# A change to a kernel

A Trainium2 kernel in Tile. Each change is traced through the code before it is run; then its result is given, and at the end why.

## The inputs

From the reference program:

~~~python
D_MODEL = 2048
BATCH = 1
SEQ = 256
DEPTH = 1
MEM_LEN = 256
ATT_HEADS = 8
HEAD_DIM = 128
ATT_WIDTH = ATT_HEADS * HEAD_DIM
IDX_HEADS = 16
IDX_DIM = 64
TOPK_MAX = 256
Q_BLOCK = 128
POOL_WINDOWS = (2, 4, 8, 16)
N_POOL = len(POOL_WINDOWS)
POOL_GROUP = 128
POOL_WIDTH = N_POOL * POOL_GROUP
MEM_HEADS = 4
MEM_WIDTH = MEM_HEADS * HEAD_DIM
N_BRANCH = 3
D_FF = 5632
ALPHA = (2 * DEPTH) ** 0.25
BETA = (8 * DEPTH) ** -0.25
LN_EPS = 1e-5
SPLIT_SIZES = (ATT_WIDTH, ATT_WIDTH, ATT_WIDTH, IDX_HEADS * IDX_DIM, IDX_DIM, IDX_HEADS, POOL_WIDTH, MEM_WIDTH, N_BRANCH * D_MODEL)
SPLIT_IDX = tuple(int(v) for v in np.cumsum(SPLIT_SIZES)[:-1])
D_IN = int(sum(SPLIT_SIZES))
kernel_name = "hybrid_dsa_pool_mem_macaron_deepnorm"
f32 = jnp.float32
_drawn_inputs = setup_inputs
def setup_inputs(seed: int = 0) -> dict:
    key = jax.random.key(seed)
    ks = jax.random.split(key, 21)
    L, D = DEPTH, D_MODEL
    def n(k, shape, scale):
        return jax.random.normal(k, shape, jnp.float32) * scale
    return {
        "x": n(ks[0], (BATCH, SEQ, D), 1.0),
        "mem": n(ks[1], (BATCH, MEM_LEN, D), 1.0),
        "w_ffn1_up": n(ks[2], (L, D, 2 * D_FF), D ** -0.5),
        "w_ffn1_down": n(ks[3], (L, D_FF, D), BETA * D_FF ** -0.5),
        "ln1_g": 1.0 + n(ks[4], (L, D), 0.02),
        "ln1_b": n(ks[5], (L, D), 0.02),
        "w_in": n(ks[6], (L, D, D_IN), D ** -0.5),
        "b_gate": n(ks[7], (L, N_BRANCH * D), 0.1),
        "w_mem_kv": n(ks[8], (L, D, 2 * MEM_WIDTH), D ** -0.5),
        "w_pool": n(ks[9], (L, N_POOL, POOL_GROUP, POOL_GROUP), POOL_GROUP ** -0.5),
        "pool_scale": 1.0 + n(ks[10], (L, POOL_WIDTH), 0.02),
        "w_br_att": n(ks[11], (L, ATT_WIDTH, D), ATT_WIDTH ** -0.5),
        "w_br_pool": n(ks[12], (L, POOL_WIDTH, D), POOL_WIDTH ** -0.5),
        "w_br_mem": n(ks[13], (L, MEM_WIDTH, D), MEM_WIDTH ** -0.5),
        "w_out": n(ks[14], (L, D, D), BETA * D ** -0.5),
        "ln2_g": 1.0 + n(ks[15], (L, D), 0.02),
        "ln2_b": n(ks[16], (L, D), 0.02),
        "w_ffn2_up": n(ks[17], (L, D, 2 * D_FF), D ** -0.5),
        "w_ffn2_down": n(ks[18], (L, D_FF, D), BETA * D_FF ** -0.5),
        "ln3_g": 1.0 + n(ks[19], (L, D), 0.02),
        "ln3_b": n(ks[20], (L, D), 0.02),
    }
def setup_inputs(seed=0):
    import zlib
    import numpy as np
    out = dict(_drawn_inputs(seed))
    spreads = {}
    factors = {'b_gate': 5.65,
     'pool_scale': 166.624,
     'ln2_g': 2.717,
     'ln2_b': 2.872,
     'ln3_g': 24.785,
     'ln3_b': 24.433,
     'mem': 4.005,
     'ln1_b': 3.775,
     'w_mem_kv': 3.942,
     'w_br_mem': 3.864,
     'w_br_att': 6.968}
    for name, (base, spread) in spreads.items():
        noise = np.random.default_rng([zlib.crc32(name.encode()), seed]).standard_normal(out[name].shape)
        drawn = base * np.exp(spread * noise) if base else spread * noise
        out[name] = __import__('jax').numpy.asarray(drawn.astype(out[name].dtype))
    for name, factor in factors.items():
        out[name] = (out[name] * factor).astype(out[name].dtype)
    return out
~~~

## The kernel

This version passes the check below.

~~~python
from contextlib import ExitStack
import numpy as np
import concourse.bass as bass
import concourse.tile as tile
from concourse import mybir
from concourse._compat import with_exitstack
F32 = mybir.dt.float32
F32R = mybir.dt.float32r
AF = mybir.ActivationFunctionType
ALU = mybir.AluOpType
AX = mybir.AxisListType
PSUM = bass.MemoryType.PSUM
DRAM = bass.MemoryType.DRAM
P = 128
SEQ = 256
D_MODEL = 2048
D_FF = 5632
KD = D_MODEL // P
KF = D_FF // P
NFF = D_FF // 512
ND = D_MODEL // 512
ATT_HEADS = 8
IDX_HEADS = 16
MEM_HEADS = 4
TOPK = 64
WINDOWS = (2, 4, 8, 16)
ALPHA = 2.0 ** 0.25
EPS = 1e-5
SCALE = P ** -0.5
BIG = 1e38
TAKEN = -3e38
W_CHUNKS = dict(q=(0, 1), k=(2, 3), v=(4, 5), qi=(6, 7), u=(8,), qm=(9,))
GL0 = 10
class Layer:
    def __init__(self, ctx, tc):
        self.tc, self.nc = tc, tc.nc
        pool = lambda name, **kw: ctx.enter_context(tc.tile_pool(name=name, bufs=1, **kw))
        self.sb = pool("sb")
        self.ps = pool("ps", space=PSUM)
        self.dram = pool("dram", space=DRAM)
        self.n = 0
    def tile(self, tag, shape, dt=F32, bufs=1):
        self.n += 1
        return self.sb.tile(shape, dt, name=f"{tag}_{self.n}", tag=tag, bufs=bufs)
    def page(self, dt=F32, tag="pg"):
        return self.tile(tag, [P, 1024], dt, 27 if tag == "pg" else 6)
    def pages(self, n, dt=F32R, tags=()):
        return [self.page(dt, tags[i] if i < len(tags) else "pg") for i in range(n)]
    def tmp(self, shape=(P, 512), dt=F32):
        return self.tile("tmp", list(shape), dt, 4)
    def acc(self):
        self.n += 1
        return self.ps.tile([P, 512], F32, name=f"acc_{self.n}", tag="acc", bufs=4)
    def tr(self):
        self.n += 1
        return self.ps.tile([P, 512], F32, name=f"tr_{self.n}", tag="tr", bufs=4)
    def split(self, h, l, src):
        self.nc.scalar.copy(h, src)
        self.nc.vector.tensor_sub(l, src, h.bitcast(F32))
    def split_scaled(self, h, l, src, scale):
        self.nc.scalar.activation(h, src, AF.Copy, scale=scale)
        self.nc.vector.scalar_tensor_tensor(l, src, scale, h.bitcast(F32), op0=ALU.mult, op1=ALU.subtract)
    def raw(self, shape=(P, 4, 512)):
        return self.tile("raw", list(shape), F32, 3)
    def load_w(self, src):
        raw = self.raw()
        self.nc.sync.dma_start(raw, src)
        out = []
        for i in range(2):
            h = self.tile("wh", [P, 2, 512], F32R, 4)
            l = self.tile("wl", [P, 2, 512], F32R, 4)
            self.split(h, l, raw[:, 2 * i:2 * i + 2, :])
            out.append((h, l))
        return out
    def gemm(self, act, w, groups, tail=0):
        nc = self.nc
        accs = [self.acc(), self.acc()]
        kts = 4 * groups
        def step(tt, kt, wh, wl):
            ah, al = act(kt, tt)
            for i, (a, b) in enumerate(((ah, wh), (ah, wl), (al, wh))):
                nc.tensor.matmul(accs[tt], lhsT=a, rhs=b, start=kt == 0 and i == 0, stop=kt == kts - 1 and i == 2)
        held = []
        for g in range(groups):
            ws = self.load_w(w[g])
            parts = [(4 * g + kk, ws[kk // 2][0][:, kk % 2, :], ws[kk // 2][1][:, kk % 2, :]) for kk in range(4)]
            if g >= groups - tail:
                held += parts
                continue
            for part in parts:
                for tt in range(2):
                    step(tt, *part)
        for tt in range(2):
            for part in held:
                step(tt, *part)
        return accs
    def act_pages(self, hp, lp):
        def act(kt, tt):
            s = slice((kt % 4) * 256 + tt * P, (kt % 4) * 256 + tt * P + P)
            return hp[kt // 4][:, s], lp[kt // 4][:, s]
        return act
    def transpose4(self, src):
        t = self.tr()
        for i in range(4):
            self.nc.tensor.transpose(t[:, i * P:(i + 1) * P], src[:, i * P:(i + 1) * P], self.ident)
        return t
    @staticmethod
    def part(page, tt):
        return page.rearrange("p (k t) -> p k t", k=4)[:, :, tt * P:(tt + 1) * P]
    def to_feature(self, src, hpage, lpage, tt, scale=None):
        t = self.transpose4(src).rearrange("p (k t) -> p k t", k=4)
        h, l = self.part(hpage, tt), self.part(lpage, tt)
        if scale is None:
            self.split(h, l, t)
        else:
            self.split_scaled(h, l, t, scale)
    def load_split_T(self, src, hp, lp):
        for i in range(2):
            raw = self.raw((P, 2, 1024))
            self.nc.sync.dma_start(raw, src[:, 8 * i:8 * i + 8, :].rearrange("p (a k) t -> p a (k t)", a=2))
            for j in range(2):
                self.split(hp[2 * i + j], lp[2 * i + j], raw[:, j, :])
    def ffn(self, xh, xl, w_up, w_down, resid, g, b, finish, before_last=None):
        nc = self.nc
        act = self.act_pages(xh, xl)
        hh, hl = [], []
        for j in range(NFF):
            a = self.gemm(act, w_up[j], 4)
            u = self.gemm(act, w_up[NFF + j], 4)
            ph, pl = self.page(F32R), self.page(F32R)
            for tt in range(2):
                t = self.tmp()
                nc.scalar.activation(t, a[tt], AF.Tanh, scale=0.5)
                nc.vector.scalar_tensor_tensor(t, t, 1.0, a[tt], op0=ALU.add, op1=ALU.mult)
                nc.vector.scalar_tensor_tensor(t, t, 0.25, u[tt], op0=ALU.mult, op1=ALU.mult)
                self.to_feature(t, ph, pl, tt)
            hh.append(ph)
            hl.append(pl)
        self.project_norm(self.act_pages(hh, hl), w_down, KF // 4, resid, g, b, finish, before_last)
    def project_norm(self, act, w, groups, resid, g, b, finish, before_last=None):
        nc = self.nc
        z = [self.page(tag="gt") for _ in range(ND)]
        gb = [self.page(tag="gt" if i < 2 else "pg") for i in range(ND)]
        stats = [self.tile("stats", [P, ND, 6], F32, 2) for _ in range(2)]
        for n in range(ND):
            s = slice(512 * n, 512 * n + 512)
            for tt in range(2):
                nc.gpsimd.dma_start(z[n][:, 512 * tt:512 * tt + 512], resid[tt * P:(tt + 1) * P, s])
            for i, v in enumerate((g, b)):
                nc.gpsimd.dma_start(gb[n][:, 512 * i:512 * i + 512],
                                    bass.AP(tensor=v.tensor, offset=v.offset + 512 * n, ap=[[0, P], [1, 512]]))
        for n in range(ND):
            if n == ND - 1 and before_last is not None:
                before_last()
            accs = self.gemm(act, w[n], groups, tail=2 if n == ND - 1 else 0)
            for tt in range(2):
                zz = z[n][:, 512 * tt:512 * tt + 512]
                nc.vector.scalar_tensor_tensor(zz, zz, ALPHA, accs[tt], op0=ALU.mult, op1=ALU.add)
                nc.vector.bn_stats(stats[tt][:, n, :], zz)
        sink = finish()
        for tt in range(2):
            with self.tc.high_priority():
                mv = self.tile("mv", [P, 8], F32, 2)
                nc.vector.bn_aggr(mv[:, 0:2], stats[tt])
                nc.vector.tensor_scalar(mv[:, 2:3], mv[:, 1:2], EPS, None, op0=ALU.add)
                nc.gpsimd.tensor_tensor(mv[:, 3:4], mv[:, 2:3], self.mhalf, op=ALU.pow)
                nc.vector.scalar_tensor_tensor(mv[:, 4:5], mv[:, 3:4], mv[:, 3:4], mv[:, 2:3],
                                               op0=ALU.mult, op1=ALU.mult)
                nc.vector.tensor_scalar(mv[:, 5:6], mv[:, 4:5], -0.5, 1.5, op0=ALU.mult, op1=ALU.add)
                nc.vector.tensor_mul(mv[:, 6:7], mv[:, 3:4], mv[:, 5:6])
                for n in range(ND):
                    zz = z[n][:, 512 * tt:512 * tt + 512]
                    nc.vector.scalar_tensor_tensor(zz, zz, mv[:, 0:1], gb[n][:, :512],
                                                   op0=ALU.subtract, op1=ALU.mult)
                    nc.vector.scalar_tensor_tensor(zz, zz, mv[:, 6:7], gb[n][:, 512:],
                                                   op0=ALU.mult, op1=ALU.add)
                    sink(tt, n, zz)
    def norm_to_feature(self, dram):
        def finish():
            hp = self.pages(ND)
            lp = self.pages(ND)
            self.out_pages = (hp, lp)
            def sink(tt, n, zz):
                self.to_feature(zz, hp[n], lp[n], tt)
                self.nc.gpsimd.dma_start(dram[tt * P:(tt + 1) * P, 512 * n:512 * n + 512], zz)
            return sink
        return finish
    def softmax(self, s, src, m):
        nc = self.nc
        st = self.tile("sm", [P, 4], F32, 4)
        nc.vector.tensor_reduce(st[:, 0:1], src, axis=AX.X, op=ALU.max, negate=True)
        nc.scalar.activation(s, src, AF.Exp, bias=st[:, 0:1], accum_out=st[:, 1:2])
        nc.vector.reciprocal(st[:, 2:3], st[:, 1:2])
        nc.vector.tensor_scalar(s, s, st[:, 2:3], None, op0=ALU.mult)
    def mm3(self, out, ah, al, bh, bl, start=True, stop=True):
        for i, (a, b) in enumerate(((ah, bh), (ah, bl), (al, bh))):
            self.nc.tensor.matmul(out, lhsT=a, rhs=b, start=start and i == 0, stop=stop and i == 2)
    def attend_heads(self, heads, qh, ql, kh, kl, vh, vl, oh, ol, base, causal, bias=None):
        nc = self.nc
        for i0 in range(0, heads, 2):
            o = self.tr()
            for i in (i0, i0 + 1):
                pt = self.tr()
                for tt in range(2):
                    m = P if causal and tt == 0 else 2 * P
                    qs = slice(i * 256 + tt * P, i * 256 + tt * P + P)
                    ks = slice(i * 256, i * 256 + m)
                    sc = self.tr()
                    self.mm3(sc[:, :m], qh[:, qs], ql[:, qs], kh[:, ks], kl[:, ks])
                    s = self.tile("s1", [P, 256], F32, 4)
                    if bias is not None:
                        dist, msel = bias
                        nc.vector.scalar_tensor_tensor(s[:, :m], dist[:, tt, :m], 2.0 ** -(base + i + 1), sc[:, :m],
                                                       op0=ALU.mult, op1=ALU.add)
                        nc.vector.tensor_tensor(s[:, :m], s[:, :m], msel[:, tt, :m], op=ALU.min)
                        self.softmax(s[:, :m], s[:, :m], m)
                    else:
                        self.softmax(s[:, :m], sc[:, :m], m)
                    for st in range(m // P):
                        c = (st * 2 + tt) * P
                        nc.tensor.transpose(pt[:, c:c + P], s[:, st * P:(st + 1) * P], self.ident)
                ph = self.tile("pt", [P, 2, 256], F32R, 2)
                pl = self.tile("pt", [P, 2, 256], F32R, 2)
                if causal:
                    for st in range(2):
                        self.split(ph[:, st, st * P:], pl[:, st, st * P:], pt[:, st * 384:st * 256 + 256])
                else:
                    self.split(ph.rearrange("p a t -> p (a t)"), pl.rearrange("p a t -> p (a t)"), pt)
                oo = o[:, (i - i0) * 256:(i - i0) * 256 + 256]
                for st in range(2):
                    t0 = P if causal and st else 0
                    vs = slice(st * 512 + i * P, st * 512 + i * P + P)
                    self.mm3(oo[:, t0:], vh[:, vs], vl[:, vs], ph[:, st, t0:], pl[:, st, t0:],
                             start=st == 0, stop=st == 1)
            c = slice(i0 * 256, i0 * 256 + 512)
            self.split(oh[:, c], ol[:, c], o)
@with_exitstack
def layer_kernel(ctx: ExitStack, tc: tile.TileContext, x, xT, memT, up1, down1, w_in, w_ki, w_wi, b_gate, w_kv, w_pool,
                 pool_scale, br_att, br_pool, br_mem, w_out, up2, down2, ln, consts, band_c, out):
    nc = tc.nc
    L = Layer(ctx, tc)
    L.ident = L.tile("ident", [P, P])
    nc.gpsimd.dma_start(L.ident, consts[:, 2048:2176])
    L.mhalf = L.tile("mhalf", [P, 1])
    nc.gpsimd.memset(L.mhalf, -0.5)
    pscale = L.tile("pscale", [P, 4])
    nc.gpsimd.dma_start(pscale, pool_scale)
    h1_d = L.dram.tile([SEQ, D_MODEL], F32, name="h1_d")
    h2_d = L.dram.tile([SEQ, D_MODEL], F32, name="h2_d")
    xh = L.pages(ND, tags=("gt",) * 3)
    xl = L.pages(ND, tags=("gt",) * 3)
    L.load_split_T(xT, xh, xl)
    mem = {}
    def load_mem():
        mem["h"], mem["l"] = L.pages(ND), L.pages(ND)
        L.load_split_T(memT, mem["h"], mem["l"])
    L.ffn(xh, xl, up1, down1, x, ln[0], ln[1], L.norm_to_feature(h1_d), load_mem)
    hh, hl = L.out_pages
    act = L.act_pages(hh, hl)
    def feature_chunk(accs, scale=None):
        ph, pl = L.page(F32R), L.page(F32R)
        for tt in range(2):
            t = L.tmp()
            if scale is None:
                nc.scalar.copy(t, accs[tt])
            else:
                nc.scalar.activation(t, accs[tt], AF.Copy, scale=scale)
            L.to_feature(t, ph, pl, tt)
        return ph, pl
    def token_chunk(accs):
        ph, pl = L.page(F32R), L.page(F32R)
        for tt in range(2):
            c = slice(512 * tt, 512 * tt + 512)
            L.split(ph[:, c], pl[:, c], accs[tt])
        return ph, pl
    mact = L.act_pages(mem["h"], mem["l"])
    km = feature_chunk(L.gemm(mact, w_kv[0], 4))
    vm = token_chunk(L.gemm(mact, w_kv[1], 4))
    def proj(name, i=0):
        return L.gemm(act, w_in[W_CHUNKS[name][i]], 4)
    dc = L.page()
    nc.gpsimd.dma_start(dc, consts[:, :1024])
    dist = dc[:, :512].rearrange("p (a s) -> p a s", a=2)
    cm = dc[:, 512:].rearrange("p (a s) -> p a s", a=2)
    kwh, kwl = L.pages(2), L.pages(2)
    raw = L.raw((P, 2, 1024))
    nc.sync.dma_start(raw, w_ki)
    for i in range(2):
        L.split(kwh[i], kwl[i], raw[:, i, :])
    rawi = L.tile("s1", [P, 256], F32, 4)
    nc.gpsimd.dma_start(rawi, w_wi)
    wih, wil = L.tile("s1", [P, 256], F32R, 4), L.tile("s1", [P, 256], F32R, 4)
    L.split(wih, wil, rawi)
    ki = L.page(F32R)
    nc.vector.memset(ki.bitcast(F32), 0.0)
    kt_ps = L.tr()
    for kt in range(KD):
        c = slice((kt % 8) * P, (kt % 8) * P + P)
        t = slice((kt % 4) * 256, (kt % 4) * 256 + 256)
        L.mm3(kt_ps[:, :256], kwh[kt // 8][:, c], kwl[kt // 8][:, c], hh[kt // 4][:, t], hl[kt // 4][:, t],
              start=kt == 0, stop=kt == KD - 1)
    for i in range(2):
        r, c = slice(64 * i, 64 * i + 64), slice(256 * i, 256 * i + 256)
        L.split(ki[r, c], ki[r, 512 + 256 * i:768 + 256 * i], kt_ps[r, :256])
    kih, kil = (ki[:, 512 * i:512 * i + 512].rearrange("p (a s) -> p a s", a=2) for i in range(2))
    wts = L.tile("wts", [P, 2, IDX_HEADS])
    for tt in range(2):
        wp = L.tr()
        for kt in range(KD):
            ah, al = act(kt, tt)
            c = slice(kt * IDX_HEADS, (kt + 1) * IDX_HEADS)
            L.mm3(wp[:, :IDX_HEADS], ah, al, wih[:, c], wil[:, c], start=kt == 0, stop=kt == KD - 1)
        nc.vector.tensor_scalar(wts[:, tt, :], wp[:, :IDX_HEADS], IDX_HEADS ** -0.5, None, op0=ALU.mult)
    sel = L.page()
    score = sel[:, :512].rearrange("p (a s) -> p a s", a=2)
    msel = sel[:, 512:].rearrange("p (a s) -> p a s", a=2)
    for ch in range(2):
        qih, qil = feature_chunk(proj("qi", ch))
        for i in range(4):
            for tt in range(2):
                m = P * (tt + 1)
                lg = L.tr()
                qs = slice(i * 256 + tt * P, i * 256 + tt * P + P)
                lgv = lg[:, :2 * m].rearrange("p (a s) -> p a s", a=2)
                L.mm3(lgv, qih[:, qs], qil[:, qs], kih[:, :, :m], kil[:, :, :m])
                rl = L.tmp()
                nc.scalar.activation(rl[:, :2 * m], lg[:, :2 * m], AF.Relu, scale=64 ** -0.5)
                for a in range(2):
                    hd = ch * 8 + i * 2 + a
                    if hd == 0:
                        nc.vector.tensor_scalar(score[:, tt, :m], rl[:, :m], wts[:, tt, 0:1], None, op0=ALU.mult)
                    else:
                        nc.vector.scalar_tensor_tensor(score[:, tt, :m], rl[:, a * m:a * m + m], wts[:, tt, hd:hd + 1],
                                                       score[:, tt, :m], op0=ALU.mult, op1=ALU.add)
    for tt in range(2):
        m = P * (tt + 1)
        work = score[:, tt, :m]
        nc.vector.tensor_tensor(work, work, cm[:, tt, :m], op=ALU.min)
        for r in range(TOPK // 8):
            m8 = L.tile("m8", [P, 8], F32, 2)
            nc.vector.max(m8, work)
            nc.vector.match_replace(work, m8, work, TAKEN)
        nc.vector.tensor_scalar(work, work, -2e38, 2 * BIG, op0=ALU.is_le, op1=ALU.mult)
        nc.vector.scalar_tensor_tensor(msel[:, tt, :m], work, -BIG, cm[:, tt, :m], op0=ALU.add, op1=ALU.min)
    qm = feature_chunk(proj("qm"), SCALE)
    mh, ml = L.page(F32R), L.page(F32R)
    L.attend_heads(MEM_HEADS, *qm, *km, *vm, mh, ml, 0, False)
    u = token_chunk(proj("u"))
    rc = L.page()
    nc.gpsimd.dma_start(rc, consts[:, 1024:2048])
    band = [L.page(F32R), L.page(F32R)]
    raw = L.raw((P, 2, 1024))
    nc.gpsimd.dma_start(raw, band_c)
    for i in range(2):
        nc.vector.tensor_copy(band[i], raw[:, i, :])
    raw = L.tmp()
    nc.gpsimd.dma_start(raw, w_pool)
    wph, wpl = L.tmp(dt=F32R), L.tmp(dt=F32R)
    L.split(wph, wpl, raw)
    ph, pl = L.page(F32R), L.page(F32R)
    for g in range(4):
        ps = L.tr()
        for st in range(2):
            for i in range(2):
                nc.tensor.matmul(ps[:, st * P:256], lhsT=u[i][:, st * 512 + g * P:st * 512 + g * P + P],
                                 rhs=band[st][:, g * 256 + st * P:g * 256 + 256],
                                 start=st == 0 and i == 0, stop=st == 1 and i == 1)
        pooled = L.tile("s1", [P, 256], F32, 4)
        nc.vector.tensor_mul(pooled, ps[:, :256], rc[:, g * 256:g * 256 + 256])
        qh, ql = L.tile("s1", [P, 256], F32R, 4), L.tile("s1", [P, 256], F32R, 4)
        L.split(qh, ql, pooled)
        mx = L.tr()
        L.mm3(mx[:, :256], wph[:, g * P:g * P + P], wpl[:, g * P:g * P + P], qh, ql)
        c = slice(g * 256, g * 256 + 256)
        L.split_scaled(ph[:, c], pl[:, c], mx[:, :256], pscale[:, g:g + 1])
    gates = {}
    def gate(c):
        for br in range(3):
            n = br * ND + c
            accs = L.gemm(act, w_in[GL0 + n], 4)
            bg = L.tmp()
            nc.gpsimd.dma_start(bg, bass.AP(tensor=b_gate.tensor, offset=b_gate.offset + 512 * n, ap=[[0, P], [1, 512]]))
            gt = gates[br, c] = L.page(tag="gt")
            for tt in range(2):
                s = gt[:, 512 * tt:512 * tt + 512]
                nc.vector.tensor_add(s, accs[tt], bg)
                nc.scalar.activation(s, s, AF.Tanh, scale=0.5)
    ah, al = L.pages(2), L.pages(2)
    def attend(hf):
        q = feature_chunk(proj("q", hf), SCALE)
        k = feature_chunk(proj("k", hf))
        v = token_chunk(proj("v", hf))
        L.attend_heads(4, *q, *k, *v, ah[hf], al[hf], 4 * hf, True, (dist, msel))
    attend(0)
    gate(0)
    attend(1)
    gate(1)
    yh, yl = [], []
    def branch(c):
        acts = ((L.act_pages(ah, al), br_att, 2), (L.act_pages([ph], [pl]), br_pool, 1),
                (L.act_pages([mh], [ml]), br_mem, 1))
        for br, (a, w, groups) in enumerate(acts):
            accs = L.gemm(a, w[c], groups)
            gt = gates[br, c]
            for tt in range(2):
                s = gt[:, 512 * tt:512 * tt + 512]
                nc.vector.scalar_tensor_tensor(s, s, 1.0, accs[tt], op0=ALU.add, op1=ALU.mult)
        yh.append(L.page(F32R))
        yl.append(L.page(F32R))
        for tt in range(2):
            g = [gates[br, c][:, 512 * tt:512 * tt + 512] for br in range(3)]
            nc.vector.tensor_add(g[0], g[0], g[1])
            nc.vector.tensor_add(g[0], g[0], g[2])
            L.to_feature(g[0], yh[c], yl[c], tt, 0.5)
    branch(0)
    gate(2)
    branch(1)
    gate(3)
    branch(2)
    branch(3)
    L.project_norm(L.act_pages(yh, yl), w_out, 4, h1_d, ln[2], ln[3], L.norm_to_feature(h2_d))
    def finish():
        def sink(tt, n, zz):
            nc.sync.dma_start(out[tt * P:(tt + 1) * P, 512 * n:512 * n + 512], zz)
        return sink
    L.ffn(*L.out_pages, up2, down2, h2_d, ln[4], ln[5], finish)
def _w(a):
    k, n = a.shape
    return np.ascontiguousarray(a.reshape(k // 512, 4, P, n // 512, 512).transpose(3, 0, 2, 1, 4))
def _t(a):
    return np.ascontiguousarray(a.T.reshape(-1, P, a.shape[0]).transpose(1, 0, 2))
def _constants():
    f = np.float32
    pos = np.arange(SEQ)
    dist = pos[None, :] - pos[:, None]
    tiles = lambda a: a.reshape(2, P, SEQ).transpose(1, 0, 2).reshape(P, 2 * SEQ)
    cnt = np.minimum(pos[None, :] + 1, np.array(WINDOWS)[:, None])
    rc = np.broadcast_to((f(1.0) / cnt.astype(f)).reshape(1, -1), (P, 4 * SEQ))
    consts = np.concatenate([tiles(dist).astype(f), tiles(np.where(dist <= 0, BIG, -BIG)).astype(f), rc,
                             np.eye(P, dtype=f)], axis=1)
    band = np.stack([((dist <= 0) & (dist > -w)).T * 1.0 for w in WINDOWS])
    band -= np.eye(SEQ)[None] * cnt[:, None, :]
    band = band.reshape(4, 2, P, SEQ).transpose(2, 1, 0, 3).reshape(P, 2, 4 * SEQ)
    return np.ascontiguousarray(consts, dtype=f), np.ascontiguousarray(band, dtype=f)
def kernel(x, mem, w_ffn1_up, w_ffn1_down, ln1_g, ln1_b, w_in, b_gate, w_mem_kv, w_pool, pool_scale, w_br_att,
           w_br_pool, w_br_mem, w_out, ln2_g, ln2_b, w_ffn2_up, w_ffn2_down, ln3_g, ln3_b):
    import concourse.bacc as bacc
    from concourse.bass_utils import run_bass_kernel_spmd
    consts, band = _constants()
    wi = np.asarray(w_in)[0]
    ki = wi[:, 4096:4160]
    rows = lambda a: np.ascontiguousarray(a.reshape(KD, P, -1).transpose(1, 0, 2))
    arrays = dict(
        x=np.ascontiguousarray(np.asarray(x)[0]),
        xT=_t(np.asarray(x)[0]),
        memT=_t(np.asarray(mem)[0]),
        up1=_w(np.asarray(w_ffn1_up)[0]),
        down1=_w(np.asarray(w_ffn1_down)[0]),
        w_in=_w(np.concatenate([wi[:, :4096], wi[:, 4176:]], axis=1)),
        w_ki=rows(np.concatenate([ki, ki], axis=1)).reshape(P, 2, 1024),
        w_wi=rows(wi[:, 4160:4176]).reshape(P, 256),
        b_gate=np.ascontiguousarray(np.asarray(b_gate)[0]),
        w_kv=_w(np.asarray(w_mem_kv)[0]),
        w_pool=np.ascontiguousarray(np.asarray(w_pool)[0].transpose(1, 0, 2)).reshape(P, 512),
        pool_scale=np.ascontiguousarray(np.asarray(pool_scale)[0].reshape(4, P).T),
        br_att=_w(np.asarray(w_br_att)[0]),
        br_pool=_w(np.asarray(w_br_pool)[0]),
        br_mem=_w(np.asarray(w_br_mem)[0]),
        w_out=_w(np.asarray(w_out)[0]),
        up2=_w(np.asarray(w_ffn2_up)[0]),
        down2=_w(np.asarray(w_ffn2_down)[0]),
    )
    for n, a in zip(("g1", "b1", "g2", "b2", "g3", "b3"), (ln1_g, ln1_b, ln2_g, ln2_b, ln3_g, ln3_b)):
        arrays[n] = np.ascontiguousarray(np.asarray(a)[0])
    arrays["consts"], arrays["band"] = consts, band
    nc = bacc.Bacc("TRN2", target_bir_lowering=False, num_devices=1)
    aps = {n: nc.dram_tensor(f"in_{n}", a.shape, mybir.dt.from_np(a.dtype), kind="ExternalInput").ap()
           for n, a in arrays.items()}
    out = nc.dram_tensor("out_0", (SEQ, D_MODEL), F32, kind="ExternalOutput").ap()
    with tile.TileContext(nc) as tc:
        layer_kernel(tc, aps["x"], aps["xT"], aps["memT"], aps["up1"], aps["down1"], aps["w_in"], aps["w_ki"],
                     aps["w_wi"], aps["b_gate"], aps["w_kv"], aps["w_pool"], aps["pool_scale"], aps["br_att"],
                     aps["br_pool"], aps["br_mem"], aps["w_out"], aps["up2"], aps["down2"],
                     [aps[n] for n in ("g1", "b1", "g2", "b2", "g3", "b3")], aps["consts"], aps["band"], out)
    r = run_bass_kernel_spmd(nc, [{f"in_{n}": a for n, a in arrays.items()}], core_ids=[0])
    return r.results[0]["out_0"].reshape(1, SEQ, D_MODEL)
~~~

## The check

Each version is built for the chip and then run in the instruction-level simulator with its race detector on. The run must end, and the outputs must be finite and agree with the reference within bounds. A version can fail by a data race, a semaphore race, a deadlock, NaN or inf, wrong values, a read of memory that it has not written, or a refusal by the build. The simulator fills memory that was never written with NaN and refuses most reads of bytes that still belong to an earlier tile. Tile gives a tile its slot at its first write; tiles of one tag take their slots in the order in which the code first writes them, while other ready work may be reordered; a deadlock over slots is found when the kernel is built.

## Change 1, to the kernel above

~~~diff
--- before.py
+++ after.py
@@ -62,17 +62,24 @@
         self.nc.vector.scalar_tensor_tensor(l, src, scale, h.bitcast(F32), op0=ALU.mult, op1=ALU.subtract)
     def raw(self, shape=(P, 4, 512)):
         return self.tile("raw", list(shape), F32, 3)
-    def load_w(self, src):
+    def load_w(self, src, paged=False, cut=False):
         raw = self.raw()
-        self.nc.sync.dma_start(raw, src)
+        if cut:
+            for i in range(2):
+                self.nc.sync.dma_start(raw[:, 2 * i:2 * i + 2, :], src[:, 2 * i:2 * i + 2, :])
+        else:
+            self.nc.sync.dma_start(raw, src)
         out = []
         for i in range(2):
-            h = self.tile("wh", [P, 2, 512], F32R, 4)
-            l = self.tile("wl", [P, 2, 512], F32R, 4)
+            if paged:
+                h, l = (self.page(F32R).rearrange("p (k n) -> p k n", k=2) for _ in range(2))
+            else:
+                h = self.tile("wh", [P, 2, 512], F32R, 4)
+                l = self.tile("wl", [P, 2, 512], F32R, 4)
             self.split(h, l, raw[:, 2 * i:2 * i + 2, :])
             out.append((h, l))
         return out
-    def gemm(self, act, w, groups, tail=0):
+    def gemm(self, act, w, groups, head=0, tail=0, before=None):
         nc = self.nc
         accs = [self.acc(), self.acc()]
         kts = 4 * groups
@@ -82,17 +89,20 @@
                 nc.tensor.matmul(accs[tt], lhsT=a, rhs=b, start=kt == 0 and i == 0, stop=kt == kts - 1 and i == 2)
         held = []
         for g in range(groups):
-            ws = self.load_w(w[g])
+            if before is not None:
+                before(g)
+            ws = self.load_w(w[g], paged=g >= groups - tail and g < groups - 2, cut=before is not None and g == 0)
             parts = [(4 * g + kk, ws[kk // 2][0][:, kk % 2, :], ws[kk // 2][1][:, kk % 2, :]) for kk in range(4)]
-            if g >= groups - tail:
-                held += parts
+            held += parts
+            if g < head - 1 or groups > g + 1 > groups - tail:
                 continue
-            for part in parts:
-                for tt in range(2):
-                    step(tt, *part)
-        for tt in range(2):
-            for part in held:
+            if g == head - 1 or g >= groups - tail:
+                order = [(tt, part) for tt in range(2) for part in held]
+            else:
+                order = [(tt, part) for part in held for tt in range(2)]
+            for tt, part in order:
                 step(tt, *part)
+            held = []
         return accs
     def act_pages(self, hp, lp):
         def act(kt, tt):
@@ -114,18 +124,19 @@
             self.split(h, l, t)
         else:
             self.split_scaled(h, l, t, scale)
-    def load_split_T(self, src, hp, lp):
-        for i in range(2):
-            raw = self.raw((P, 2, 1024))
-            self.nc.sync.dma_start(raw, src[:, 8 * i:8 * i + 8, :].rearrange("p (a k) t -> p a (k t)", a=2))
-            for j in range(2):
-                self.split(hp[2 * i + j], lp[2 * i + j], raw[:, j, :])
-    def ffn(self, xh, xl, w_up, w_down, resid, g, b, finish, before_last=None):
+    def load_split_T(self, src, hp, lp, i, cuts=1):
+        raw = self.raw((P, 1024))
+        n = 1024 // cuts
+        for j in range(cuts):
+            c = slice(j * n, j * n + n)
+            self.nc.scalar.dma_start(raw[:, c], src[:, 4 * i:4 * i + 4, :].rearrange("p k t -> p (k t)")[:, c])
+            self.split(hp[i][:, c], lp[i][:, c], raw[:, c])
+    def ffn(self, xh, xl, w_up, w_down, resid, g, b, finish, before_last=None, before=None):
         nc = self.nc
         act = self.act_pages(xh, xl)
         hh, hl = [], []
         for j in range(NFF):
-            a = self.gemm(act, w_up[j], 4)
+            a = self.gemm(act, w_up[j], 4, head=2 if j == 0 and before is None else 0, before=before if j == 0 else None)
             u = self.gemm(act, w_up[NFF + j], 4)
             ph, pl = self.page(F32R), self.page(F32R)
             for tt in range(2):
@@ -152,7 +163,7 @@
         for n in range(ND):
             if n == ND - 1 and before_last is not None:
                 before_last()
-            accs = self.gemm(act, w[n], groups, tail=2 if n == ND - 1 else 0)
+            accs = self.gemm(act, w[n], groups, tail=4 if n == ND - 1 else 0)
             for tt in range(2):
                 zz = z[n][:, 512 * tt:512 * tt + 512]
                 nc.vector.scalar_tensor_tensor(zz, zz, ALPHA, accs[tt], op0=ALU.mult, op1=ALU.add)
@@ -235,7 +246,7 @@
             c = slice(i0 * 256, i0 * 256 + 512)
             self.split(oh[:, c], ol[:, c], o)
 @with_exitstack
-def layer_kernel(ctx: ExitStack, tc: tile.TileContext, x, xT, memT, up1, down1, w_in, w_ki, w_wi, b_gate, w_kv, w_pool,
+def layer_kernel(ctx: ExitStack, tc: tile.TileContext, x, xT, memT, up1, down1, w_in, w_kw, b_gate, w_kv, w_pool,
                  pool_scale, br_att, br_pool, br_mem, w_out, up2, down2, ln, consts, band_c, out):
     nc = tc.nc
     L = Layer(ctx, tc)
@@ -249,12 +260,14 @@
     h2_d = L.dram.tile([SEQ, D_MODEL], F32, name="h2_d")
     xh = L.pages(ND, tags=("gt",) * 3)
     xl = L.pages(ND, tags=("gt",) * 3)
-    L.load_split_T(xT, xh, xl)
     mem = {}
     def load_mem():
         mem["h"], mem["l"] = L.pages(ND), L.pages(ND)
-        L.load_split_T(memT, mem["h"], mem["l"])
-    L.ffn(xh, xl, up1, down1, x, ln[0], ln[1], L.norm_to_feature(h1_d), load_mem)
+        for i in range(ND):
+            L.load_split_T(memT, mem["h"], mem["l"], i)
+    def load_x(g):
+        L.load_split_T(xT, xh, xl, g, 2 if g == 0 else 1)
+    L.ffn(xh, xl, up1, down1, x, ln[0], ln[1], L.norm_to_feature(h1_d), load_mem, load_x)
     hh, hl = L.out_pages
     act = L.act_pages(hh, hl)
     def feature_chunk(accs, scale=None):
@@ -284,33 +297,38 @@
     cm = dc[:, 512:].rearrange("p (a s) -> p a s", a=2)
     kwh, kwl = L.pages(2), L.pages(2)
     raw = L.raw((P, 2, 1024))
-    nc.sync.dma_start(raw, w_ki)
+    nc.sync.dma_start(raw, w_kw)
     for i in range(2):
         L.split(kwh[i], kwl[i], raw[:, i, :])
-    rawi = L.tile("s1", [P, 256], F32, 4)
-    nc.gpsimd.dma_start(rawi, w_wi)
-    wih, wil = L.tile("s1", [P, 256], F32R, 4), L.tile("s1", [P, 256], F32R, 4)
-    L.split(wih, wil, rawi)
     ki = L.page(F32R)
     nc.vector.memset(ki.bitcast(F32), 0.0)
-    kt_ps = L.tr()
+    kw_ps = L.tr()
     for kt in range(KD):
         c = slice((kt % 8) * P, (kt % 8) * P + P)
         t = slice((kt % 4) * 256, (kt % 4) * 256 + 256)
-        L.mm3(kt_ps[:, :256], kwh[kt // 8][:, c], kwl[kt // 8][:, c], hh[kt // 4][:, t], hl[kt // 4][:, t],
+        L.mm3(kw_ps[:, :256], kwh[kt // 8][:, c], kwl[kt // 8][:, c], hh[kt // 4][:, t], hl[kt // 4][:, t],
               start=kt == 0, stop=kt == KD - 1)
+    kw = L.tile("s1", [P, 256], F32, 4)
+    nc.scalar.copy(kw, kw_ps[:, :256])
+    kwsh, kwsl = L.tile("s1", [P, 256], F32R, 4), L.tile("s1", [P, 256], F32R, 4)
+    L.split(kwsh[:64, :], kwsl[:64, :], kw_ps[:64, :256])
+    both = L.tile("both", [64, P], F32R)
+    for i in range(2):
+        nc.vector.tensor_copy(both[:, 64 * i:64 * i + 64], L.ident[:64, :64])
+    kb_ps = L.tr()
+    for i, v in enumerate((kwsh, kwsl)):
+        nc.tensor.matmul(kb_ps[:, 256 * i:256 * i + 256], lhsT=both, rhs=v[:64, :], start=True, stop=True)
     for i in range(2):
         r, c = slice(64 * i, 64 * i + 64), slice(256 * i, 256 * i + 256)
-        L.split(ki[r, c], ki[r, 512 + 256 * i:768 + 256 * i], kt_ps[r, :256])
+        nc.scalar.copy(ki[r, c], kb_ps[r, :256])
+        nc.vector.tensor_copy(ki[r, 512 + 256 * i:768 + 256 * i], kb_ps[r, 256:])
     kih, kil = (ki[:, 512 * i:512 * i + 512].rearrange("p (a s) -> p a s", a=2) for i in range(2))
     wts = L.tile("wts", [P, 2, IDX_HEADS])
+    wt_ps = L.tr()
     for tt in range(2):
-        wp = L.tr()
-        for kt in range(KD):
-            ah, al = act(kt, tt)
-            c = slice(kt * IDX_HEADS, (kt + 1) * IDX_HEADS)
-            L.mm3(wp[:, :IDX_HEADS], ah, al, wih[:, c], wil[:, c], start=kt == 0, stop=kt == KD - 1)
-        nc.vector.tensor_scalar(wts[:, tt, :], wp[:, :IDX_HEADS], IDX_HEADS ** -0.5, None, op0=ALU.mult)
+        nc.tensor.transpose(wt_ps[:, tt * P:tt * P + P], kw[:, tt * P:tt * P + P], L.ident)
+        nc.vector.tensor_scalar(wts[:, tt, :], wt_ps[:, tt * P + 64:tt * P + 64 + IDX_HEADS], IDX_HEADS ** -0.5, None,
+                                op0=ALU.mult)
     sel = L.page()
     score = sel[:, :512].rearrange("p (a s) -> p a s", a=2)
     msel = sel[:, 512:].rearrange("p (a s) -> p a s", a=2)
@@ -448,7 +466,6 @@
     from concourse.bass_utils import run_bass_kernel_spmd
     consts, band = _constants()
     wi = np.asarray(w_in)[0]
-    ki = wi[:, 4096:4160]
     rows = lambda a: np.ascontiguousarray(a.reshape(KD, P, -1).transpose(1, 0, 2))
     arrays = dict(
         x=np.ascontiguousarray(np.asarray(x)[0]),
@@ -457,8 +474,7 @@
         up1=_w(np.asarray(w_ffn1_up)[0]),
         down1=_w(np.asarray(w_ffn1_down)[0]),
         w_in=_w(np.concatenate([wi[:, :4096], wi[:, 4176:]], axis=1)),
-        w_ki=rows(np.concatenate([ki, ki], axis=1)).reshape(P, 2, 1024),
-        w_wi=rows(wi[:, 4160:4176]).reshape(P, 256),
+        w_kw=rows(np.concatenate([wi[:, 4096:4160]] + [wi[:, 4160:4176]] * 4, axis=1)).reshape(P, 2, 1024),
         b_gate=np.ascontiguousarray(np.asarray(b_gate)[0]),
         w_kv=_w(np.asarray(w_mem_kv)[0]),
         w_pool=np.ascontiguousarray(np.asarray(w_pool)[0].transpose(1, 0, 2)).reshape(P, 512),
@@ -478,8 +494,7 @@
            for n, a in arrays.items()}
     out = nc.dram_tensor("out_0", (SEQ, D_MODEL), F32, kind="ExternalOutput").ap()
     with tile.TileContext(nc) as tc:
-        layer_kernel(tc, aps["x"], aps["xT"], aps["memT"], aps["up1"], aps["down1"], aps["w_in"], aps["w_ki"],
-                     aps["w_wi"], aps["b_gate"], aps["w_kv"], aps["w_pool"], aps["pool_scale"], aps["br_att"],
+        layer_kernel(tc, aps["x"], aps["xT"], aps["memT"], aps["up1"], aps["down1"], aps["w_in"], aps["w_kw"], aps["b_gate"], aps["w_kv"], aps["w_pool"], aps["pool_scale"], aps["br_att"],
                      aps["br_pool"], aps["br_mem"], aps["w_out"], aps["up2"], aps["down2"],
                      [aps[n] for n in ("g1", "b1", "g2", "b2", "g3", "b3")], aps["consts"], aps["band"], out)
     r = run_bass_kernel_spmd(nc, [{f"in_{n}": a for n, a in arrays.items()}], core_ids=[0])
~~~

### Trace

1. The hunks, in order.
   - `load_w`: gains `paged` (weights as views of "pg" pages instead of "wh"/"wl") and `cut` (two DMAs into one "raw" tile).
   - `gemm`: gains `head`, `before` and a general `held` list; two PSUM "acc" tiles as before.
   - `load_split_T`: now handles one page pair per call, with one "raw" tile of [128, 1024] and 1 or 2 DMAs on the ACT queue.
   - `ffn`: passes `head=2` or `before` to the first gemm.
   - `project_norm`: `tail` goes from 2 to 4 on the last n.
   - `layer_kernel`: `load_mem` calls `load_split_T` four times; `load_x` feeds xT group by group.
   - Index keys and weights: one `w_kw` input, new tiles `kw`, `kwsh`, `kwsl` ("s1"), `both`, and PSUM tiles `kw_ps`, `kb_ps`, `wt_ps` ("tr").
   - Host: `w_kw` replaces `w_ki` and `w_wi`.

2. `cut`. It is set only when `before` is given and g = 0. The DMAs write raw[:, 0:2, :] and raw[:, 2:4, :], and the splits for i = 0, 1 read exactly those halves. All 2048 columns are written before their reads.

3. `paged`. A page of 1024 columns viewed as "p (k n) -> p k n" with k=2 gives [128, 2, 512], the "wh" shape. The later index `[:, kk % 2, :]` matches.

4. `gemm` order.
   - head=2, tail=0, groups=4: g=0 continues since 0 < 1; g=1 equals head-1, so 8 parts run for tt=0 and then tt=1; g=2 and g=3 run interleaved. Two groups hold four "wh" and four "wl", exactly the 4 buffers.
   - groups=11, tail=4: g=0..6 run at once. For g=7, 8, 9 the test 11 > g+1 > 7 holds, so they are held. g=10 runs 16 parts. g=7 and 8 are paged (8 pages); g=9 and 10 use 4 "wh" and 4 "wl".
   - groups=4, tail=4: g=0, 1, 2 are held and g=3 runs all. kt=0 starts and kt=15 stops for each tt.
   - With head=tail=0 no group is held: `groups > g + 1 > groups` is false. The accumulation flags therefore stay one start and one stop per bank.

5. `load_x`. Group g of the first gemm calls `load_x(g)` and writes xh[g] and xl[g]; `act` reads page kt//4 = g. For g=0 the cuts cover columns 0:512 and 512:1024. The "raw" order is x0, w0, x1, w1, and so on, and each x raw drains into pages that are free at the start. Every page has its bytes before its first matmul.

6. `load_mem`, pages first. It runs at n=3 of ffn1's `project_norm`, before the last gemm is traced. How many "pg" slots are free then?
   - hh and hl: 11 + 11 = 22.
   - gb: `tag="gt" if i < 2 else "pg"` gives 2.
   - z is in "gt". xh[3] and xl[3], which were in "pg", end with the last up gemm.
   - Total 24 of 27, so 3 are free. The hh and hl pages are read in every n; hh[0] has its last read in group 0 of the n=3 gemm. None of the 22 ends before that gemm runs, and the gb pages end later still, in the normalisation.

7. `load_mem`, "raw" next. `self.tile("raw", list(shape), F32, 3)` has 3 slots. The first writes in code order are now m0, m1, m2, m3 (four tiles), then w of n=3, g=0. Tracing the slots:
   - m0: split writes h0 and l0, taking pages 25 and 26. m0 is then released.
   - m1: the ACT copy writes h1, page 27. `tensor_sub(l, src, h.bitcast(F32))` must write l1, a 28th page, and no slot is free. m1 stays live because that subtract still has to read it.
   - m2: its DMA fills a slot; its split needs h2, which comes after l1 in the tag's order. m2 stays live.
   - m3: takes the slot that m0 gave up and stays live for the same reason.
   - w for n=3, g=0: needs a "raw" slot, and m1, m2, m3 hold all three.

8. Can anything break the ring? l1 needs hh[0] or another page to end. hh[0] ends with n=3 group 0. Those matmuls need "wh"/"wl" made from that group's raw. That raw needs m1, m2 or m3 to end, and each of them needs l1 or a later page. Reordering of ready work does not help, since first writes within "raw" keep code order and m3 precedes the weight tile. The earlier n=0..2 gemms do finish and free their raws, but those slots are what m0, m1 and m2 receive. The cycle is closed.

9. Does the same count condemn the earlier version? There `load_mem` used two raws of two page pairs each: A fills h0, l0, h1 and stalls at l1, and B waits. Two slots are held and the third passes weight group 0, so hh[0] and hl[0] end and l1 gets its page. The passing code is consistent with the 3-slot arithmetic; the fourth raw is what removes the last slot.

10. Other `tail=4` pages. In ffn2 there is no `load_mem`: groups 0..6 release up to 14 pages before groups 7 and 8 ask for 8 with 3 free. In the w_out step yh and yl are 8 pages and the gb pages 2, so 8 more can be had once earlier pages end. No second ring shows.

11. Index path.
   - `w_kw` has 64 + 4·16 = 128 columns, so [128, 16·128] reshapes to (128, 2, 1024).
   - `kw_ps` rows 0:64 are the keys and rows 64:128 four copies of the weights.
   - After the transpose the columns 64:80 hold the 16 head weights, which the `tensor_scalar` reads.
   - `both` is [64, 128], two identities; its matmuls read only rows 0:64 of `kwsh` and `kwsl`, which `L.split(kwsh[:64, :], ...)` wrote. The output duplicates the keys on rows 64:128, written to `ki` by row half.
   - The two kb matmuls use disjoint columns of one bank, each with start. The second start clears bits, not data, as the Trainium skill's PSUM page states, and neither half accumulates afterwards. "s1" holds 3 of 4.

12. SBUF bytes per partition: pg 110592, gt 24576, raw 24576, wh and wl 32768, tmp 8192, s1 4096, pt 4096, ident 512, both 512, which sum to 209920. Small tiles padded to 32 B add 640, giving 210560, below the about 208 KiB that the Trainium skill's SBUF page leaves usable. Close, yet it fits.

13. Weighing. The index path, the gemm order and the space stand up. The slot ring of steps 6 to 8 depends on no timing: 27 pages less 24, three raw slots, four memory raws ahead of the weight raw. It should surface while the kernel is being built, as a deadlock over slots in ffn1's last down-projection, ahead of any simulated value.

Verdict before the run: it deadlocks (chance of passing: 4 in 100).

### Result

The version deadlocked.

~~~text
DeadlockException: Deadlock detected!
Tile pg_752_4570 (needed by I-4580, InstTensorTensor from kernel.py::59) is waiting for a slot of tag 'pg' of pool 'sb' (bufs=27); all of that tag's slots are held by pg_110_675, pg_111_676, pg_160_975, pg_161_976, pg_210_1275, pg_211_1276, pg_260_1575, pg_261_1576, pg_310_1875, pg_311_1876, pg_360_2175, pg_361_2176, pg_410_2475, pg_411_2476, pg_460_2775, pg_461_2776, pg_510_3075, pg_511_3076, pg_560_3375, pg_561_3376, pg_572_3405, pg_573_3406, pg_60_375, pg_61_376, pg_747_4565, pg_748_4566, pg_751_4569.
Tile raw_761_4591 (needed by I-4592, InstDMACopy from kernel.py::71) is waiting for a slot of tag 'raw' of pool 'sb' (bufs=3); all of that tag's slots are held by raw_756_4577, raw_757_4581, raw_758_4585.
If the tiles on a line above must be live at the same time, raise bufs= for their tag or give some of them another tag.
  line 496, in kernel: with tile.TileContext(nc) as tc:
~~~

## Trying a fix

Steps 6 to 8 found this ring. `pg_752` is l1, the 28th page, waiting at line 59; `raw_756`, `raw_757` and `raw_758` are m1, m2, m3; `raw_761` is the weight tile of line 71. Each memory raw must follow the weight group that frees its pages.

~~~diff
--- before.py
+++ after.py
@@ -162,7 +162,6 @@
                                     bass.AP(tensor=v.tensor, offset=v.offset + 512 * n, ap=[[0, P], [1, 512]]))
         for n in range(ND):
-            if n == ND - 1 and before_last is not None:
-                before_last()
-            accs = self.gemm(act, w[n], groups, tail=4 if n == ND - 1 else 0)
+            last = n == ND - 1
+            accs = self.gemm(act, w[n], groups, tail=4 if last else 0, before=before_last if last else None)
             for tt in range(2):
                 zz = z[n][:, 512 * tt:512 * tt + 512]
@@ -262,8 +261,9 @@
     xl = L.pages(ND, tags=("gt",) * 3)
     mem = {}
-    def load_mem():
-        mem["h"], mem["l"] = L.pages(ND), L.pages(ND)
-        for i in range(ND):
-            L.load_split_T(memT, mem["h"], mem["l"], i)
+    def load_mem(g):
+        if g == 0:
+            mem["h"], mem["l"] = L.pages(ND), L.pages(ND)
+        if g < ND:
+            L.load_split_T(memT, mem["h"], mem["l"], g)
     def load_x(g):
         L.load_split_T(xT, xh, xl, g, 2 if g == 0 else 1)
~~~

Before group g, up to group 3, memory needs 2g + 2 pages, and 3 + 2g are available once groups 0 to g - 1 end, so code order can proceed. The tight count comes later: 8 memory pages plus 8 paged weight pages against 3 + 14 = 17. `cut` now also applies there, but both halves are written before use. No tile grows. A fault in the later index path, hidden until now, is the main remaining risk. Chance of passing: 88 in 100.

The patched version passed the check.

The run confirms that the ring is gone and that ffn1's 16 of 17 pages suffice; it was not run on a chip. "Each memory raw must follow the weight group that frees its pages" is too strong: two may stall ahead of group 0's weights. The patch cures the fault and gives up queuing all memory loads ahead of the gemm. Staging memory again in two raws of two page pairs each should, by the count of step 9, also break the ring; that is untested.

## Why change 1 failed

Tiles of one tag are first written in code order, by the check's statement, so a loader may stall ahead of the gemm that frees its pages only while it leaves a staging slot for that gemm's weights. Before the change, two memory raws of two page pairs each left the third slot free. Four raws of one pair each do not.

On a chip. The build stops while the instructions are being ordered, so no program exists and nothing reaches a chip.

The trace in hindsight. The forecast was right. Steps 6 to 8 decided it and hold. The byte total in step 12 recounts to 210560. Step 9's account of the older two-raw loader also recounts. The patched version leaves the index path, the paging in `load_w`, the value `tail=4` and the tile sizes as the change wrote them, and its passing run agrees with the trace on them. Step 10 left ffn1's own paged groups uncounted: 8 memory pages and 8 paged weight pages draw on 3 free pages and the 14 that groups 0 to 6 release, and the patched version passes with that one page to spare.

To carry over. When a loader's staging tiles are traced ahead of the gemm that frees its destination pages, and share a tag with that gemm's own load, count the staging tiles that can stall on those pages: if they fill the tag, the gemm's load behind them never starts.
